# A change to a kernel

A Trainium2 kernel in raw Bass. Each change is traced through the code before it is run; then its result is given, and at the end why.

## The inputs

From the reference program:

~~~python
D_MODEL = 2048
BATCH = 1
SEQ = 128
DEPTH = 2
DEC_BATCH = 1
DEC_SEQ = 256
PAST_LEN = 128
GRID_W = 64
HEAD_DIM = 128
N_Q_HEADS = 12
N_KV_HEADS = 4
Q_PER_KV = N_Q_HEADS // N_KV_HEADS
ATTN_WIDTH = N_Q_HEADS * HEAD_DIM
KV_WIDTH = N_KV_HEADS * HEAD_DIM
WINDOW = 128
BLOCK = 128
ROPE_THETA = 10000.0
FOURIER_GROUPS = 4
FOURIER_WIDTH = D_MODEL // 4
FOURIER_GROUP_DIM = FOURIER_WIDTH // FOURIER_GROUPS
POOL_WINDOWS = (2, 4, 8, 16)
POOL_WIDTH = D_MODEL // 2
POOL_GROUP_DIM = POOL_WIDTH // len(POOL_WINDOWS)
SGU_HEADS = 4
SGU_WIDTH = D_MODEL // 2
SGU_GROUP_DIM = SGU_WIDTH // SGU_HEADS
SGU_CHUNK = 128
MIX_WIDTH = ATTN_WIDTH + FOURIER_WIDTH
IN_WIDTH = 2 * ATTN_WIDTH + 2 * KV_WIDTH + 2 * FOURIER_WIDTH
EVEN_SPLITS = (ATTN_WIDTH, ATTN_WIDTH + KV_WIDTH, ATTN_WIDTH + 2 * KV_WIDTH,
               2 * ATTN_WIDTH + 2 * KV_WIDTH, 2 * ATTN_WIDTH + 2 * KV_WIDTH + FOURIER_WIDTH)
N_ATTN_LAYERS = (DEPTH + 1) // 2
N_POOL_LAYERS = DEPTH // 2
EPS = 1e-6
def setup_inputs(seed: int = 0) -> dict:
    key = jax.random.key(seed)
    ks = jax.random.split(key, 18)
    f32 = jnp.float32
    nrm = lambda k, shp: jax.random.normal(k, shp, f32)
    d_inv = D_MODEL ** -0.5
    return {
        "x_prompt": nrm(ks[0], (BATCH, SEQ, D_MODEL)),
        "x_sample": nrm(ks[1], (DEC_BATCH, DEC_SEQ, D_MODEL)),
        "cache_k": nrm(ks[2], (DEC_BATCH, N_ATTN_LAYERS, PAST_LEN, N_KV_HEADS, HEAD_DIM)),
        "cache_v": nrm(ks[3], (DEC_BATCH, N_ATTN_LAYERS, PAST_LEN, N_KV_HEADS, HEAD_DIM)),
        "c": nrm(ks[4], (DEC_BATCH, D_MODEL)),
        "c_ctx": nrm(ks[5], (D_MODEL,)),
        "w_ada": nrm(ks[6], (DEPTH, D_MODEL, 3 * D_MODEL)) * (0.5 * d_inv),
        "b_ada": nrm(ks[7], (DEPTH, 3 * D_MODEL)) * 0.02,
        "norm_pre": 1.0 + 0.02 * nrm(ks[8], (DEPTH, D_MODEL)),
        "norm_post": 1.0 + 0.02 * nrm(ks[9], (DEPTH, D_MODEL)),
        "w_in": nrm(ks[10], (DEPTH, D_MODEL, IN_WIDTH)) * d_inv,
        "w_out": nrm(ks[11], (DEPTH, MIX_WIDTH, D_MODEL)) * (MIX_WIDTH ** -0.5),
        "attn_sink": 0.5 * nrm(ks[12], (N_ATTN_LAYERS, N_Q_HEADS)),
        "pool_w": nrm(ks[13], (N_POOL_LAYERS, len(POOL_WINDOWS), POOL_GROUP_DIM, POOL_GROUP_DIM)) * (POOL_GROUP_DIM ** -0.5),
        "pool_scale": 1.0 + 0.02 * nrm(ks[14], (N_POOL_LAYERS, POOL_WIDTH)),
        "sgu_norm": 1.0 + 0.02 * nrm(ks[15], (N_POOL_LAYERS, SGU_WIDTH)),
        "sgu_w": nrm(ks[16], (N_POOL_LAYERS, SGU_HEADS, SGU_CHUNK, SGU_CHUNK)) * (SGU_CHUNK ** -0.5),
        "sgu_b": 1.0 + 0.02 * nrm(ks[17], (N_POOL_LAYERS, SGU_HEADS, SGU_CHUNK)),
    }
def setup_inputs(seed=0):
    import zlib
    import numpy as np
    out = dict(_drawn_inputs(seed))
    spreads = {}
    factors = {'norm_pre': 2.951,
     'norm_post': 6.972,
     'attn_sink': 64.0,
     'pool_scale': 64.0,
     'sgu_norm': 58.352,
     'sgu_b': 61.271,
     'cache_k': 8.0,
     'cache_v': 8.0}
    for name, (base, spread) in spreads.items():
        noise = np.random.default_rng([zlib.crc32(name.encode()), seed]).standard_normal(out[name].shape)
        drawn = base * np.exp(spread * noise) if base else spread * noise
        out[name] = __import__('jax').numpy.asarray(drawn.astype(out[name].dtype))
    for name, factor in factors.items():
        out[name] = (out[name] * factor).astype(out[name].dtype)
    return out
~~~

## The kernel

This version passes the check below. Parts that the changes do not touch are left out, as marked.

~~~python
from contextlib import ExitStack
import concourse.bass as bass
from concourse import mybir
F32 = mybir.dt.float32
F32R = mybir.dt.float32r
BF16 = mybir.dt.bfloat16
ALU = mybir.AluOpType
ACT = mybir.ActivationFunctionType
AX = mybir.AxisListType
P = 128
D = 2048
TOKS = 3
NT = TOKS * P
KT = D // P
CW = 512
PIECES = 4
PIECE = D // PIECES
HEADS, KV_HEADS, HD = 12, 4, 128
Q_PER_KV = HEADS // KV_HEADS
ATT = HEADS * HD
EPS = 1e-6
SCALE = HD ** -0.5
WINDOWS = (2, 4, 8, 16)
GROUP = 256
HALF_F = P + 1
IN_CHUNKS = [
# ... lines 27 to 31 left out
N_IN = len(IN_CHUNKS[0])
N_OUT = D // CW
PER_LAYER = N_IN + N_OUT
CHUNKS = [(layer, kind, col) for layer in range(2)
          for kind, col in IN_CHUNKS[layer] + [("out", CW * j) for j in range(N_OUT)]]
NTH = [sum(x[:2] == CHUNKS[c][:2] for x in CHUNKS[:c]) for c in range(len(CHUNKS))]
ROPED = {"k": 0, "q": 1}
GATED = {"ga": 0, "gb": ATT, "gc": 0, "gd": 1024}
L1 = PER_LAYER
LAST = (L1 - 1,)
PAIRS = [(L1 + N_IN + 2 * n, L1 + N_IN + 2 * n + 1) for n in range(2)]
PAIR_OF = {c: p for p, pair in enumerate(PAIRS) for c in pair}
FIRST_PAIR, LAST_PAIR = PAIRS[0][0], len(PAIRS) - 1
PAIR_STEPS = 28
STEPS = [PAIR_STEPS if c in PAIR_OF else KT for c in range(len(CHUNKS))]
HALF_KT = KT // 2
UPS = HALF_KT // 2
PAIR_SEQ = [(op, u) for op in ("b11", "b21", "t1", "b22", "t2") for u in range(UPS)]
PAIR_SEQ += [("t3", 0), ("t3", 1), ("t4", 0), ("t3", 2), ("t3", 3), ("t4", 1), ("t4", 2), ("t4", 3)]
PAIR_SUMS = {"b11": (("W", "a1", True), ("X", "A11", True)), "b21": (("Z", "A12", True), ("W", "a2", False)),
             "t1": (("Y0", "H1", True),), "b22": (("V", "H5", True), ("Y1", "E", True)), "t2": (("X", "G", False),),
             "t3": (("V", "a1", False), ("S", "H3", True)), "t4": (("X", "A22", False),)}
PAIR_OUT = [(0, 0, "W", "b21"), (0, 1, "Z", "b21"), (1, 1, "Y1", "b22"), (1, 0, "V", "t3"), (1, 2, "S", "t3"),
            (0, 2, "X", "t4")]
KEPT_SUMS = (("X", "b11"), ("X", "t2"), ("S", "t3"))
KEEP_P1, KEEP_U2, KEEP_P7 = range(3)
JOINS = {1: 1, "rest": 2, 2: 3, 4: 4, 5: 5}
PAIR_END = (1, 0, 2)
END_ORDER = [(1, 0), (1, 1), (1, 2), (1, 3), (0, 0), (0, 1), (0, 2), (2, 0), (2, 1), (2, 2), (2, 3)]
LATE_SLOT = 3
X_PARTS = [(0, 6), (6, 12), (12, KT)]
TILE_KS = 6
TILE_ORDER = (1, 2, 0)
PLACE = {t: n for n, t in enumerate(TILE_ORDER)}
FINAL = TILE_ORDER[-1]
DIAG_KS = 4
SPLIT_KS = 3
TWO_ENGINES = (1, 2)
X_ORDER = [(TILE_ORDER[0], j) for j in (3, 0, 1, 2)] + [(t, j) for t in TILE_ORDER[1:] for j in (3, 0)]
X_ORDER += [(t, j) for j in (1, 2) for t in TILE_ORDER[1:]]
NTH_PIECE = {x: n for n, x in enumerate(X_ORDER)}
EARLY = D - PIECE
SHIFT_COL, SCALE_COL, GATE_COL = 0, 1, 2
BLOCKS = [(0, GATE_COL), (1, SCALE_COL), (1, SHIFT_COL), (1, GATE_COL)]
GATE_BLOCK = (0, 3)
SCALE_BLOCK, SHIFT_BLOCK = 1, 2
BIAS_ROW = {m: m for m in range(4)}
WEIGHT_ROW = {SCALE_BLOCK: 4, GATE_BLOCK[0]: 5, GATE_BLOCK[1]: 6}
GROUPS = 4
HALF_K = D // 2
WRING = 3
RAW = 4
OPEN_RAW = 2 * RAW
FIRST_RAW = 4
EXTRA_AT = 8
def first_slot(n):
    return n % FIRST_RAW if n < EXTRA_AT else (FIRST_RAW + n - EXTRA_AT) % (FIRST_RAW + 1)
def first_turn(n):
    return sum(first_slot(i) == first_slot(n) for i in range(n + 1))
FIRST = 3
GATE_AT = [(FIRST, s) for s in (10, 12, 14)]
GATE_AT += [(FIRST + 1, s) for s in (2, 4, 8, 10, 12, 14)] + [(FIRST + 2, s) for s in (4, 8, 10, 12, 14)]
GATE_AT += [(c, s) for c in range(FIRST + 3, FIRST + 6) for s in range(4, KT, 2)]
SHIFT_AT = [(FIRST + 6, 3 + 17 * n // 10) for n in range(2 * KT)]
DOT_BLOCKS = [(GATE_BLOCK[0], GATE_AT), (SHIFT_BLOCK, SHIFT_AT)]
DOT_TILES = [(m, j) for m, _ in DOT_BLOCKS for j in range(KT)]
NTH_TILE = {x: n for n, x in enumerate(DOT_TILES)}
DOT_SLOTS = 2
BEFORE_DFT = sum(c * KT + s < (FIRST + 4) * KT + KT - 2 for c, s in GATE_AT) // 2 + DOT_SLOTS
SCALE_AT = (7, 23, 39, 53, 67, 77, 89, 103)
LATE_LOADS = KT
VALUES_LAG = 2
KEPT, SPILLED = 0, (1, 2)
ROUNDS = KT // 2
STAGES = [[0], [1]] + [[2 * r, 2 * r + 1] for r in range(1, ROUNDS)]
STAGE_OF = {k: b for b, ks in enumerate(STAGES) for k in ks}
SLOTS = [2 * len(ks) for ks in STAGES]
VISITS = [2 if b < 3 else 1 for b in range(len(STAGES))]
PAIR = [SLOTS[b] // VISITS[b] for b in range(len(STAGES))]
def round_order(r):
    return (2, 0, 1) if r % 2 == 0 else (1, 0, 2)
OPENING = [(2, 0), (0, 0), (2, 1), (0, 1), (1, 0), (1, 1)]
OPENING += [(c, 2 * r + i) for r in range(1, ROUNDS) for c in round_order(r) for i in range(2)]
HALVES = [(c, r) for r in range(ROUNDS) for c in round_order(r)]
HALVES += [(c, h) for c in range(FIRST, len(CHUNKS)) for h in range(STEPS[c] // 2)]
NTH_HALF = {ch: n for n, ch in enumerate(HALVES)}
PAIR_HALF = NTH_HALF[FIRST_PAIR, 0]
def pair_half(p, op, u):
    return NTH_HALF[PAIRS[p][0], 0] + PAIR_SEQ.index((op, u))
def of_pair(half):
    c, h = HALVES[half]
    p = PAIR_OF[c]
    return (p, *PAIR_SEQ[half - NTH_HALF[PAIRS[p][0], 0]])
def w_slot(half):
    if half < PAIR_HALF:
        return half % WRING
    n = (half - PAIR_HALF) % (WRING + 1)
    return (PAIR_HALF + n) % WRING if n < WRING else LATE_SLOT
def w_before(half):
    return half - WRING if half < PAIR_HALF + WRING else half - WRING - 1
UNITS = [[(c, h)] for c, h in HALVES if c < FIRST]
UNITS += [[(c, h), (c, h + 1)] for c, h in HALVES if c >= FIRST and c not in PAIR_OF and h % 2 == 0]
NTH_UNIT = {ch: n for n, unit in enumerate(UNITS) for ch in unit}
STAYS = []
# ... lines 136 to 141 left out
NTH_STAY = {(c, k): n for n, (c, a, b) in enumerate(STAYS) for k in range(a, b + 1)}
def bank_set(c):
    return (c > 0) if c < FIRST else (c + 1) % 2
def head_units():
    return [(g, t, h) for g in range(HEADS // 4) for t in range(TOKS) for h in range(4)]
def timetable():
    at = {}
    def put(c, s, *entry):
        c, s = (c + s // KT, s % KT) if c not in PAIR_OF else (c + s // PAIR_STEPS, s % PAIR_STEPS)
        at.setdefault(("at", c, s), []).append(entry)
    def pre(c, *entry):
        at.setdefault(("pre", c), []).append(entry)
    def first(n, *entry):
        put(*OPENING[n], *entry)
    pre(0, "x_total")
    pre(0, "warm", OPENING[0][0], 14)
# ... lines 158 to 198 left out
    after = [NTH_HALF[L1, h] for h in range(2)]
# ... lines 200 to 240 left out
    put(L1, 1, "h_a", 2)
    put(L1, 1, "late_tile")
    put(L1, 1, "piece", FINAL, 1)
    put(L1, 1, "h_b", 2)
    put(L1, 1, "xn", 1, 1)
    put(L1, 3, "piece", TILE_ORDER[1], 2)
    put(L1, 3, "piece", FINAL, 2)
    put(L1, 4, "xn", 1, 2)
    put(L1, 6, "xn", 1, 3)
    for k in range(SPLIT_KS, KT):
        put(L1, k - 2 if k < 5 else k - 3, "h", 1, k)
    for c, (layer, kind, _) in enumerate(CHUNKS):
        nxt = c + 1
        if c in PAIR_OF:
            continue
        if kind == "out":
            for n in range(2):
                put(c, 3 + n, "gate_y", c, n)
            if c not in LAST:
                for t in range(TOKS):
                    put(nxt, t, "evac", c, t)
            continue
        step = {"k": 3, "q": 3, "vd": 2}.get(kind, 1)
        if c == KEPT:
            for t in range(TOKS):
                put(FIRST - 1, 14 + t // 2, "evac", c, t)
            continue
        if c == SPILLED[0]:
            first(-4, "evac", c, 1)
            first(-3, "turn", c, 0)
            first(-2, "evac", c, 2)
            first(-2, "turn", c, 1)
            put(FIRST, 0, "turn", c, 2)
            continue
        in_attention = False
        for t in range(TOKS):
            put(nxt, 2 * t + 1 if in_attention else step * t, "evac", c, t)
            if kind in ROPED:
                put(nxt, (step * t + 2) // 2 * 2 + 1, "turn", c, t)
            if kind == "vd":
                put(nxt, step * t + 1, "evac2", c, t)
                put(nxt, step * t + 5, "mix", c, t)
    begin = 4
    for n in range(HEADS * TOKS + VALUES_LAG):
        put(FIRST, begin + 2 * n, "attend", n)
        if 0 < n <= HEADS * TOKS:
            put(FIRST, begin + 2 * n, "turn_p", n - 1)
        if n < HEADS * TOKS:
            put(FIRST, begin + 2 * n, "exp", n)
    for g in range(HEADS // 4):
        put(FIRST, begin + 2 * (12 * g + 11) + 4, "denominator", g)
    for k in range(8):
        put(8, k, "o", 0, k)
        put(L1 + 5 + k // 4, 6 + k % 4, "o", 1, k)
        for layer in range(2):
            put(layer * L1 + N_IN, k + 1, "o", layer, 8 + k)
    for g in range(4):
        put(9, 3 + 3 * g, "dft_ctx", g)
        put(9, 4 + 3 * g, "dft_lat", g)
        put(9, 5 + 3 * g, "dft_ch", g)
        c, s = L1 + 1 + g // 2, 4 + 4 * (g % 2)
        for j in range(2):
            put(c, s + j, "pool", g, j)
            put(c, s + 2 + j, "pool_mix", g, j)
    for g in range(GROUPS):
        for i in range(2):
            put(FIRST, SCALE_AT[2 * g + i], "ada", g, i)
        put(FIRST, SCALE_AT[2 * g + 1] + 4, "ada_cols", g)
    for m, dots_at in DOT_BLOCKS:
        assert len(dots_at) == 2 * KT
        for n, (c, s) in enumerate(dots_at):
            put(c, s, "dot", m, n // 2, n % 2)
        put(c, s + 1, "mods", m)
    for i in range(LATE_LOADS):
        for n in range(4):
            put(L1 + 1, 2 * (4 * i + n) + 4 * (i // 8), "late_dot", i, n // 2, n % 2)
    put(L1 + 9, 5, "mods", GATE_BLOCK[1])
    put(10, 5, "mods", SCALE_BLOCK)
    pre(FIRST_PAIR, "round", PAIR_HALF + 2)
    pre(FIRST_PAIR, "split", PAIR_HALF + 2)
    put(L1 + 8, 8, "combine", "H3")
    for i, entry in ((9, "H1"), (10, "G"), (11, "E")):
        put(FIRST_PAIR, i, "combine", entry)
    for i, entry in ((11, "H1"), (13, "E"), (15, "H5"), (22, "G"), (34, "H3")):
        put(FIRST_PAIR, i, "round_combined", entry)
        put(FIRST_PAIR, i + 2, "split_combined", entry)
    for p, (c, _) in enumerate(PAIRS):
        for u in range(UPS):
            put(c, 19 + 2 * u, "sum", p, u)
        for i, n in ((8, 0), (14, 1), (10, 2)) if p else ((3, 0), (4, 1), (5, 2)):
            put(c, i, "pair_gate", p, n)
        put(c, 29, "pair_gate", p, 3)
        for i, n in ((9, KEEP_P1), (40, KEEP_U2), (50, KEEP_P7)):
            put(c, i, "keep", p, n)
        if p < LAST_PAIR:
            joins = (27, 1), (42, "rest"), (44, 2), (57, 4), (61, 5)
            squares = (22, 0), (31, 1), (47, 2), (52, 3), (60, 4), (64, 5)
            takes = (26, 0), (34, 1), (50, 2), (56, 3), (63, 4), (67, 5)
        else:
            joins = (27, 1), (41, "rest"), (42, 2), (51, 4)
            squares = (22, 0), (31, 1), (44, 2), (50, 3), (51, 4)
            takes = (26, 0), (34, 1), (46, 2), (52, 3), (53, 4)
        for what, steps in (("join", joins), ("square", squares), ("take", takes)):
            for i, n in steps:
                put(c, i, what, p, n)
    p, c = LAST_PAIR, PAIRS[-1][0]
    put(c, 14, "table_end")
    for i, t in ((35, 0), (36, 1)):
        put(c, i, "y_sum", t)
    put(c, 46, "y_end", 1)
    put(c, 47, "invert_end", 1)
    for i, j in ((47, 0), (48, 1), (50, 2), (50, 3)):
        put(c, i, "piece_end", 1, j)
    put(c, 52, "y_end", 0)
    put(c, 54, "invert_end", 0)
    put(c, 54, "piece_end", 0, 0)
    put(c, 55, "piece_end", 0, 1)
    put(c, 55, "scale_piece", 0, 3)
    pre(len(CHUNKS), "y_sum", 2)
    pre(len(CHUNKS), "join", p, 5)
    pre(len(CHUNKS), "square", p, 5)
    pre(len(CHUNKS), "piece_end", 0, 2)
    pre(len(CHUNKS), "take", p, 5)
    pre(len(CHUNKS), "y_end", 2)
    pre(len(CHUNKS), "invert_end", 2)
    for j in range(PIECES):
        pre(len(CHUNKS), "piece_end", 2, j)
    for layer, (c, s) in enumerate(((9, 6), (L1 + 9, 6))):
        put(c, s, "gate_turn", layer)
        put(c, s + 4, "gate_store", layer)
    return at
SIDE = {"first_ada", "first_cols", "h", "h_a", "h_b", "ada", "ada_cols", "gate_turn", "turn", "turn_p", "attend", "o", "dft_ctx", "dft_lat",
        "dft_ch", "pool", "pool_mix", "mix"}
def places():
    yield ("pre", 0)
    for c, s in OPENING:
        yield ("at", c, s)
    for c in range(FIRST, len(CHUNKS)):
        yield ("pre", c)
        for s in range(STEPS[c]):
            yield ("at", c, s)
    yield ("pre", len(CHUNKS))
def hybrid_step(nc, x_prompt, x_sample, x_turned, cond_cols, cond_flat, ada_first, first_cols, ada_tiles, ada_groups, ada_halves,
                mod_cols, w_in, w_out, cache_kt,
                cache_v, sink_units, pool_w, pool_scale, sgu_norm, sgu_wt, sgu_bt,
                identity, rope, window_mask, dft, pool_mats,
                y_prompt, y_sample, new_k, new_v):
    table = timetable()
    side = [e for p in places() for e in table.get(p, ()) if e[0] in SIDE]
    assert len(set(side)) == len(side)
    side_at, used = {}, [0, 0]
    last_ada = side.index(("first_ada", len(STAGES) - 1, VISITS[-1] - 1))
    attention = [n for n, e in enumerate(side) if e[0] == "attend"]
    b = 0
    for n, e in enumerate(side):
        if e[0] == "first_ada":
            b = 1
            if e[2]:
                side_at[e] = side_at["first_ada", e[1], 0]
                continue
        elif n < last_ada:
            b = 0
        elif attention[0] <= n <= attention[-1]:
            b = 0 if e[0] == "attend" else 1
        else:
            b = 1 - b
        side_at[e] = (b, used[b])
        used[b] += 1
    def opening_loads():
        yield from (("first_ada", 0, 0), ("first_ada", 0, 1), ("mm", 0), ("mm", 1))
        yield from (("first_ada", 1, 0), ("first_ada", 1, 1), ("mm", 2))
        yield from (("first_ada", 2, 0), ("first_ada", 2, 1), ("mm", 3), ("first_ada", 2, 2), ("first_ada", 2, 3))
        yield from (("mm", 4), ("mm", 5), ("first_ada", 3, 0))
        for b in range(3, len(STAGES)):
            for i in range(1, 4):
                yield ("mm", 3 * (b - 1) + i - 1)
                yield ("first_ada", b, i)
            if b + 1 < len(STAGES):
                yield ("first_ada", b + 1, 0)
# ... lines 420 to 440 left out
    OPEN_LOADS = sum(len(unit) == 1 for unit in UNITS)
# ... lines 442 to 451 left out
    with ExitStack() as ctx:
        place = [(nc.sbuf_base + 63) // 64 * 64]
        def tensor(name, shape, dt=F32, at=None):
            size = 4
            for n in shape:
                size *= n
            if at is None:
                at = place[0]
                place[0] += (size + 31) // 32 * 32
            return nc.alloc_sbuf_tensor_at(name, [P, *shape], dt, offset=at)
# ... lines 462 to 518 left out
        def in_area(name, shape, at):
            return tensor(name, shape, at=area + 4 * at)
# ... lines 521 to 556 left out
        gate_rows = nc.dram_tensor("gate_rows", (2, 2, D), F32).ap()
        cond_rows = nc.dram_tensor("cond_rows", (2, D), F32).ap()
        dot_slots = [dot_raw, dot_raw2]
        bank = [ctx.enter_context(nc.psum_tensor(f"bank{i}", [P, CW], F32)) for i in range(8)]
# ... lines 561 to 579 left out
        def acc(c, t):
            if c in PAIR_OF:
                p, role, _ = out_role[c, t]
                return bank[roles[p][role]]
            return bank[3 * bank_set(c) + t]
        def kept_place(p, n):
            i = 1 if n == KEEP_U2 else 0
            return kept_late[:, i, :] if p else mixed[:, i, D // 2:D // 2 + CW]
        full_of = {"H5": 0, "H3": 1, "H1": 2, "E": 3, "G": 4}
        nth_full = {"H3": 1, "H5": 2, "H1": 3, "G": 4, "E": 5}
        nth_combined = {"H1": 1, "E": 2, "H5": 3, "G": 4, "H3": 5}
        def combined(name, part):
            if name == "E":
                return o_low[:, part, :, 2 * P:NT]
            i = ("H1", "G", "H3").index(name)
            return h_op[:, part, 0:HALF_KT, i * P:(i + 1) * P]
        def combined_slice(name, part, j):
            if name == "H5":
                return h5_lo[j // 4][:, j % 4, :] if part else h5_hi[:, j, :]
            return combined(name, part)[:, j, :]
        def w_parts(half):
            i = w_slot(half)
            return (w_late[:, 0, :, :], w_late[:, 1, :, :]) if i == LATE_SLOT else (w_hi[:, i, :, :], w_lo[:, i, :, :])
        def sem(name):
            return ctx.enter_context(nc.semaphore(name))
# ... lines 605 to 642 left out
        lo_ready = sem("lo_ready")
# ... lines 644 to 678 left out
        vn_ready = sem("vn_ready")
        grown_a = [sem(f"grown_a{u}") for u in range(UPS)]
        grown_c = [sem(f"grown_c{u}") for u in range(UPS)]
        kept = sem("kept")
        joined = sem("joined")
        taken = sem("taken")
        t2_summed = sem("t2_summed")
        combined_full = sem("combined_full")
        combined_hi = sem("combined_hi")
# ... lines 688 to 691 left out
        def side_bank(e):
            return bank[6 + side_at[e][0]]
        def wait_full(eng, *e):
            eng.wait_ge(side_full[side_at[e][0]], side_at[e][1] + 1)
        def wait_free(eng, *e):
            eng.wait_ge(side_free[side_at[e][0]], side_at[e][1] + 1)
        def filled(ins, e):
            ins.then_inc(side_full[side_at[e][0]], 1)
        def freed(ins, e):
            ins.then_inc(side_free[side_at[e][0]], 1)
        def wait_acc(eng, c, t):
            if c in PAIR_OF:
                eng.wait_ge(taken, nth_take[c, t] + 1)
            elif CHUNKS[c][1] in ROPED:
                eng.wait_ge(roped_ready, nth_roped[c, t] + 1)
            else:
                if c in LAST:
                    t = PLACE[t]
                before = sum(CHUNKS[b][1] not in ROPED and bank_set(b) == bank_set(c) for b in range(c))
                eng.wait_ge(acc_free[bank_set(c)], TOKS * before + t + 1)
        def wait_chunk(eng, c):
            eng.wait_ge(mm_done, NTH_HALF[c, KT // 2 - 1] + 1)
        def wait_stage(eng, p, op):
            eng.wait_ge(mm_done, pair_half(p, op, UPS - 1) + 1)
        def wait_kept(eng, p, n):
            eng.wait_ge(kept, len(KEPT_SUMS) * p + n + 1)
        def wait_joined(eng, p, n):
            eng.wait_ge(joined, len(JOINS) * p + JOINS[n])
        def wait_tile(eng, c, t):
            if t != FINAL:
                eng.wait_ge(y_done, (TOKS - 1) * LAST.index(c) + PLACE[t] + 1)
            else:
                wait_chunk(eng, c)
        def wait_spilled(eng, n, t):
            eng.wait_ge(spilled, TOKS * n + t + 1)
        def wait_load(eng, *what):
            n = nth_load[what]
            if n < OPEN_LOADS:
                eng.wait_ge(open_in[n % OPEN_RAW], 16 * (n // OPEN_RAW + 1))
            else:
                n -= OPEN_LOADS
                eng.wait_ge(raw_in[n % RAW], 16 * (n // RAW + 1))
        def half_ahead(p):
            if p[0] == "at" and p[2] % 2 and not (p[1] in LAST and p[2] > KT - TILE_KS):
                half = NTH_HALF[p[1], p[2] // 2] + (3 if p[1] in PAIR_OF else 2)
                return half if half < len(HALVES) else None
        def pair_source(p, op, u):
            start = {"b21": "b21", "b22": "b22", "t3": "b22"}.get(op, "b11")
            return raw[:, pair_slot[p, start, u // 2], u % 2 * 2 * CW:(u % 2 + 1) * 2 * CW]
        def wait_pair_source(eng, p, op, u):
            if op[0] == "b":
                eng.wait_ge(raw_in[pair_slot[p, op, u // 2]], 16 * pair_turn[p, op, u // 2])
            elif op == "t3":
                eng.wait_ge(grown_c[u], 16 * (p + 1))
            elif op == "t2":
                eng.wait_ge(t2_summed, UPS * p + u + 1)
            else:
                eng.wait_ge(grown_a[u], 16 * (2 * p + ("t1", "t4").index(op) + 1))
        def half_source(half):
            if half >= PAIR_HALF:
                return pair_source(*of_pair(half))
            u = NTH_UNIT[HALVES[half]]
            n = nth_load["mm", u]
            if n < OPEN_LOADS:
                return open_raw[:, n % OPEN_RAW, :]
            i = UNITS[u].index(HALVES[half])
            return raw[:, n % RAW, i * 2 * CW:(i + 1) * 2 * CW]
        def wait_h(eng, layer, k):
            eng.wait_ge(h_ready, layer * KT + k + 1)
        def wait_piece(eng, t, j):
            eng.wait_ge(x_ready, NTH_PIECE[t, j] + 1)
        def nth_op(kind, layer, k):
            return 2 * KT * layer + (KT if kind == "o" else 0) + k
# ... lines 765 to 777 left out
        def gate_of(layer, k):
            kinds = (("ga", "gb"), ("gc", "gd"))[layer]
            col = k * P
            for c, (at_layer, kind, _) in enumerate(CHUNKS):
                if at_layer == layer and kind in kinds and GATED[kind] + CW * NTH[c] == col // CW * CW:
                    return c
        def sq_place(c, t):
            j = CHUNKS[c][2] // CW
            return {2: 3, 3: 2}.get(j, j) if t == TOKS - 1 else j
        block = ctx.enter_context(nc.Block())
        @block.sync
        def _(sp):
            for i, (a, b) in enumerate(X_PARTS):
                sp.dma_start(x_t[:, a:b, :], x_turned[:, a:b, :]).then_inc(x_in[i], 16)
            def wait_used(old):
                if old[0] == "mm":
                    sp.wait_ge(lo_ready, NTH_HALF[UNITS[old[1]][-1]] + 1)
                elif old[0] == "late":
                    sp.wait_ge(late_dotted, 4 * (old[1] + 1))
                elif old[2] % 2 == 0:
                    sp.wait_ge(ada_done, 2 * old[1] + old[2] // 2 + 1)
                else:
                    wait_full(sp, "ada", old[1], old[2] // 2)
            for what in loads:
                if what[0] == "first_ada":
# ... lines 803 to 811 left out
                    b, i = what[1:]
                    sp.dma_start(first_place[first_slot(n)], ada_first[sum(SLOTS[:b]) + i])\
                        .then_inc(first_raw_in[first_slot(n)], 16)
                    continue
# ... lines 816 to 839 left out
            for p, (c, _) in enumerate(PAIRS):
                layer, _, col = CHUNKS[c]
                for op in ("b11", "b21", "b22"):
                    for v in range(2):
# ... lines 844 to 846 left out
                        elif p:
                            sp.wait_ge(lo_ready, pair_half(p - 1, "t3" if op == "b11" else "t4", 2 * v + 1) + 1)
                        else:
                            wait_used(ring[len(ring) - RAW + 2 * (op == "b21") + v])
# ... lines 851 to 853 left out
            def store_piece(t, j):
                dst = y_prompt[0] if t == 0 else y_sample[0, (t - 1) * P:t * P, :]
                cols = slice(j * PIECE, (j + 1) * PIECE)
                sp.dma_start(dst[:, cols], x[:, t, cols]).then_inc(stored, 16)
            for n, (t, j) in enumerate(END_ORDER):
                sp.wait_ge(x_ready, len(X_ORDER) + n + 1)
                store_piece(t, j)
                if (t, j) == (2, 0):
                    sp.wait_ge(piece_added, 1)
                    store_piece(0, 3)
            sp.wait_ge(stored, 16 * TOKS * PIECES)
            sp.wait_ge(k_stored, 16)
            sp.wait_ge(v_stored, 16)
        @block.gpsimd
        def _(pool):
            pool.memset(cond[:, :, :], 0.0).then_inc(cleared, 1)
            pool.memset(eps[:, :], EPS).then_inc(cleared, 1)
            pool.memset(ones[:, :], 1.0).then_inc(cleared, 1)
            def load_tiles(first, last):
                for n in range(first, last):
                    m, j = DOT_TILES[n]
                    slot = n % DOT_SLOTS
                    if n >= DOT_SLOTS:
                        pool.wait_ge(dotted, 2 * (n - DOT_SLOTS + 1))
                    pool.dma_start(dot_slots[slot][:, :], ada_tiles[n // KT, j]).then_inc(dot_in[slot], 16)
            def load_half(i):
                if i == 0:
                    pool.wait_ge(x_crossed, TOKS)
                    pool.wait_ge(x_parts, 2 * TOKS)
                else:
                    pool.wait_ge(late_dotted, 4 * LATE_LOADS // 2)
                pool.dma_start(cond_half[:, :, :],
                               cond_rows[:, i * HALF_K:(i + 1) * HALF_K].partition_broadcast(P)).then_inc(half_in, 16)
            def load_pool_w(g):
                if g >= 2:
                    wait_full(pool, "pool_mix", g - 2, 1)
                pool.dma_start(pool_w_sb[:, g % 2, :, :],
                               pool_w[0, g].rearrange("(a p) n -> p a n", p=P))\
                    .then_inc(pool_w_in[g % 2], 16)
            pool.dma_start(ident[:, :], identity).then_inc(const_in, 16)
            pool.dma_start(first_c[:, :, :], first_cols).then_inc(first_in, 16)
            pool.dma_start(cond_fl[:, :], cond_flat).then_inc(cond_fl_in, 16)
            wait_h(pool, 0, 0)
            pool.dma_start(mod_c[:, :, :], mod_cols).then_inc(mod_in, 16)
            wait_full(pool, "first_ada", len(STAGES) - 1, 0)
            pool.dma_start(rope_sb[:, :, :, :], rope).then_inc(attn_in, 16)
            pool.dma_start(mask_sb[:, :, :], window_mask).then_inc(attn_in, 16)
            pool.dma_start(cache_k_sb[:, :, :], cache_kt).then_inc(attn_in, 16)
            pool.dma_start(cache_v_sb[:, :], cache_v).then_inc(attn_in, 16)
            pool.dma_start(sinks[:, :], sink_units.partition_broadcast(P)).then_inc(attn_in, 16)
            wait_spilled(pool, NTH_STAY[SPILLED[0], KT - 1], 0)
            pool.dma_start(new_k, partial[:, 0, 0, :]).then_inc(k_stored, 16)
            wait_acc(pool, v_chunk, 0)
            pool.dma_start(new_v, v_nat[:, 0, :]).then_inc(v_stored, 16)
            wait_h(pool, 0, KT - 1)
            load_tiles(0, DOT_SLOTS)
            pool.wait_ge(roped_ready, nth_roped[SPILLED[1], TOKS - 1] + 1)
            wait_full(pool, "turn", SPILLED[1], 0)
            pool.wait_ge(k_stored, 16)
            pool.wait_ge(cond_saved, 16)
            pool.dma_start(cond_sb[:, :, :], cond_rows.partition_broadcast(P)).then_inc(cond_rows_in, 16)
            load_tiles(DOT_SLOTS, BEFORE_DFT)
            wait_full(pool, "attend", len(units) + VALUES_LAG - 1)
            pool.dma_start(dft_sb[:, :], dft).then_inc(dft_in, 16)
            load_tiles(BEFORE_DFT, 2 * KT)
            pool.wait_ge(dotted, 2 * len(DOT_TILES))
            for t in range(TOKS):
                src = x_prompt[0] if t == 0 else x_sample[0, (t - 1) * P:t * P, :]
                pool.dma_start(x[:, t, :], src).then_inc(x_again, 16)
            wait_full(pool, "dft_ch", 3)
            pool.dma_start(pool_m[:, :], pool_mats).then_inc(pool_in, 16)
            pool.dma_start(pool_s[:, :], pool_scale.partition_broadcast(P)).then_inc(pool_in, 16)
            pool.dma_start(sgu_w_sb[:, :, :], sgu_wt).then_inc(pool_in, 16)
            pool.dma_start(sgu_b_sb[:, :], sgu_bt).then_inc(pool_in, 16)
            for g in range(2):
                load_pool_w(g)
            load_half(0)
            for g in range(2, 4):
                load_pool_w(g)
            wait_free(pool, "pool_mix", 3, 1)
            wait_free(pool, "pool_mix", 3, 0)
            pool.dma_start(sgu_n[:, :], sgu_norm.partition_broadcast(P)).then_inc(sgu_in, 16)
            load_half(1)
            def add_weights(p, op, u):
                source, side, low = {"t1": ("b11", 1, 0), "t3": ("b22", 1, 0), "t4": ("t2", 0, HALF_KT)}[op]
                pool.wait_ge(lo_ready, pair_half(p, source, u) + 1)
                layer, _, col = CHUNKS[PAIRS[p][side]]
                k = low + 2 * u
                pool.dma_start(pair_source(p, op, u), w_out[layer, col // CW][:, k * CW:(k + 2) * CW],
                               accum_op=ALU.add).then_inc((grown_c if op == "t3" else grown_a)[u], 16)
            for p in range(len(PAIRS)):
                for u in range(UPS):
                    add_weights(p, "t1", u)
                for u in range(UPS):
                    add_weights(p, "t3", u)
                for u in range(UPS):
                    add_weights(p, "t4", u)
            cols = slice(3 * PIECE, 4 * PIECE)
            pool.wait_ge(piece_scaled, 1)
            pool.tensor_tensor(x[:, 0, cols], x[:, 0, cols], mixed[:, 0, cols], ALU.add).then_inc(piece_added, 1)
        @block.tensor
        def _(pe):
            def operand(layer, kind, part, k, t):
                src = o_low if kind == "out" and k < 8 else h_op
                return src[:, part, k, t * P:(t + 1) * P]
            def tile_steps(c, t):
                layer, kind, _ = CHUNKS[c]
                out = acc(c, t)[:, :]
                for k in range(KT - TILE_KS, KT):
                    half = NTH_HALF[c, k // 2]
                    if k % 2 == 0:
                        pe.wait_ge(lo_ready, half + 1)
                    hi, lo = (w[:, k % 2, :] for w in w_parts(half))
                    pe.matmul(out, operand(layer, kind, 0, k, t), hi, start=False, stop=False)
                    pe.matmul(out, operand(layer, kind, 0, k, t), lo, start=False, stop=False)
                    last = pe.matmul(out, operand(layer, kind, 1, k, t), hi, start=False, stop=k == KT - 1)
                    if t == FINAL and k % 2:
                        last.then_inc(mm_done, 1)
                if t != FINAL:
                    last.then_inc(y_done, 1)
            def pair_operand(name, part, j):
                if name in nth_combined:
                    return combined_slice(name, part, j)
                k = j + (HALF_KT if name[-1] == "2" else 0)
                t = 0 if name[0] == "a" else int(name[1])
                return operand(1, "out", part, k, t)
            def pair_step(c, s):
                half = NTH_HALF[c, s // 2]
                p, op, u = of_pair(half)
                sums = PAIR_SUMS[op]
                if s % 2 == 0:
                    pe.wait_ge(lo_ready, half + 1)
                if len(sums) == 2:
                    work = [(sums[s % 2], j) for j in (2 * u, 2 * u + 1)]
                else:
                    work = [(sums[0], 2 * u + s % 2)]
                for (role, name, begins), j in work:
                    if j == 0:
                        if begins:
                            if holder[p, role][0] == "rest":
                                wait_joined(pe, *holder[p, role][::-1])
                            else:
                                wait_acc(pe, *holder[p, role])
                        else:
                            n = {("X", "t2"): KEEP_P1, ("X", "t4"): KEEP_U2}.get((role, op))
                            if n is not None:
                                wait_kept(pe, p, n)
                        if name in nth_combined:
                            pe.wait_ge(combined_ready, nth_combined[name])
                    if p == 0 and op in ("b11", "b21"):
                        wait_free(pe, "o", 1, j + (HALF_KT if op == "b21" else 0))
                    out = bank[roles[p][role]][:, :]
                    hi, lo = (w[:, j % 2, :] for w in w_parts(half))
                    pe.matmul(out, pair_operand(name, 0, j), hi, start=begins and j == 0, stop=False, skip_group_check=True)
                    pe.matmul(out, pair_operand(name, 0, j), lo, start=False, stop=False, skip_group_check=True)
                    last = pe.matmul(out, pair_operand(name, 1, j), hi, start=False, stop=j == HALF_KT - 1,
                                     skip_group_check=True)
                if s % 2:
                    last.then_inc(mm_done, 1)
            def k_step(c, k):
                if c in PAIR_OF:
                    pair_step(c, k)
                    return
                layer, kind, _ = CHUNKS[c]
                half = NTH_HALF[c, k // 2]
                if k == 0 and c == FIRST:
                    wait_acc(pe, KEPT, TOKS - 1)
                if k == 0 and c == FIRST + 1:
                    wait_spilled(pe, len(STAYS) - 1, TOKS - 1)
                if k == 0 and c > FIRST + 1:
                    wait_acc(pe, c - 2, TOKS - 1)
                begin, end = 0, KT - 1
# ... lines 1026 to 1058 left out
            def late_tile():
                half = NTH_HALF[L1, 0]
                out = acc(L1, FINAL)[:, :]
                for k in range(2):
                    wait_h(pe, 1, k)
                    hi, lo = (w[:, k, :] for w in w_parts(half))
                    pe.matmul(out, operand(1, "uc", 0, k, FINAL), hi, start=k == 0, stop=False)
                    pe.matmul(out, operand(1, "uc", 0, k, FINAL), lo, start=False, stop=False)
                    last = pe.matmul(out, operand(1, "uc", 1, k, FINAL), hi, start=False, stop=False)
                last.then_inc(mm_done, 1)
            def warm_products(c, count):
                pe.wait_ge(const_in, 16)
                if c > FIRST:
                    wait_acc(pe, c - 2, TOKS - 1)
                for _ in range(count):
                    pe.matmul(acc(c, TOKS - 1)[:, 0:P], ident[:, :], ident[:, :], start=True, stop=True)
            def column_x(i):
                pe.wait_ge(cleared, 3)
                pe.wait_ge(x_summed, i + 1)
                for t in range(TOKS):
                    last = pe.matmul(acc(KEPT, 0)[:, 2 * t:2 * t + 2], x_sums[:, i, t * P:(t + 1) * P], ones[:, 0:2],
                                     start=i == t == 0, stop=i == len(X_PARTS) - 1, skip_group_check=True)
                last.then_inc(x_totalled, 1)
            def spread_x():
                for t in range(TOKS):
                    pe.wait_ge(x_inverted, t + 1)
                    last = pe.matmul(acc(KEPT, 1)[:, t * P:(t + 1) * P], ones[:, :], x_diag[:, t, :],
                                     start=True, stop=True)
                last.then_inc(x_spread, 1)
# ... lines 1088 to 1269 left out
        def _(act):
            own = [0]
            def then_own(ins):
                own[0] += 1
                ins.then_inc(act_own, 1)
                act.wait_ge(act_own, own[0])
            def round_half(half):
                if half >= PAIR_HALF:
                    wait_pair_source(act, *of_pair(half))
                else:
                    wait_load(act, "mm", NTH_UNIT[HALVES[half]])
                if half == PAIR_HALF + WRING:
                    act.wait_ge(late_dotted, 4 * LATE_LOADS)
                elif half >= WRING:
                    act.wait_ge(mm_done, w_before(half) + 1)
                src = half_source(half)
                act.activation(w_parts(half)[0].rearrange("p k n -> p (k n)"), src, ACT.Copy).then_inc(hi_ready, 1)
            def norm_x():
                for i, (a, b) in enumerate(X_PARTS):
                    act.wait_ge(x_in[i], 16)
                    act.activation(x_sq[:, a:b, :], x_t[:, a:b, :], ACT.Square).then_inc(x_squared, 1)
                act.activation(junk[:, 0:1], eps[:, :], ACT.Sqrt)
                act.wait_ge(x_totalled, len(X_PARTS))
                act.activation(stat[:, 6, :], acc(KEPT, 0)[:, 0:2 * TOKS].rearrange("p (t n) -> p t n", n=2)[:, :, 0],
                               ACT.Sqrt, scale=1.0 / D, bias=eps[:, :]).then_inc(x_root, 1)
            def norm_piece(j):
                act.wait_ge(diag_ready, PLACE[TOKS - 1] + 1)
                wait_piece(act, TOKS - 1, j)
                cols = slice(j * PIECE, (j + 1) * PIECE)
                act.activation(mixed[:, TOKS - 1, cols], x[:, TOKS - 1, cols], ACT.Copy,
                               scale=stat[:, 7, TOKS - 1:TOKS]).then_inc(xn_act, 1)
            def square_y(c, t):
                n = TOKS * nth_out[c] + (PLACE[t] if c in LAST else t)
                j = CHUNKS[c][2] // CW
                if n:
                    act.wait_ge(y_squared, n)
                if c in LAST:
                    wait_tile(act, c, t)
                else:
                    wait_chunk(act, c)
                act.activation(y_junk, acc(c, t)[:, :], ACT.Square, accum_out=sq[:, t, j:j + 1])\
                    .then_inc(y_squared, 1)
            def square_pair(p, i):
                side, t, _, op = PAIR_OUT[i]
                c = PAIRS[p][side]
                act.wait_ge(y_squared, TOKS * N_OUT + nth_take[c, t])
                if i in JOINS:
                    wait_joined(act, p, i)
                else:
                    wait_stage(act, p, op)
                act.activation(y_junk, acc(c, t)[:, :], ACT.Square,
                               accum_out=sq[:, t, sq_place(c, t):sq_place(c, t) + 1]).then_inc(y_squared, 1)
            def keep_values(e):
                g, t, i = units[e[1] - VALUES_LAG]
                h = 4 * g + i
                return act.activation(mixed[:, t, h * HD:(h + 1) * HD], side_bank(e)[:, NT:NT + HD], ACT.Copy)
            def part(e):
# ... lines 1327 to 1395 left out
                elif what == "round_combined":
                    act.wait_ge(combined_full, nth_full[e[1]])
                    act.activation(h5_hi[:, :, :] if e[1] == "H5" else combined(e[1], 0), o_full[:, full_of[e[1]], :, :], ACT.Copy).then_inc(combined_hi, 1)
                elif what == "keep":
                    p, n = e[1:]
# ... lines 1401 to 1407 left out
                elif what == "pair_gate":
# ... lines 1409 to 1415 left out
                    elif n == 0:
                        wait_acc(act, FIRST_PAIR - 1, TOKS - 1)
                        act.wait_ge(gate_stored, 16 * (layer + 1))
                    act.dma_start(ada_row[:, :] if n == 2 else silu[:, n_cond, :],
# ... lines 1420 to 1429 left out
                elif what == "table_end":
                    act.wait_ge(y_squared, TOKS * N_OUT + len(PAIR_OUT) * LAST_PAIR)
                    then_own(act.activation(junk[:, 0:1], eps[:, :], ACT.Sqrt))
                elif what == "y_end":
# ... lines 1434 to 1587 left out
        def _(dve):
            own = [0]
            def then_own(ins):
                own[0] += 1
                ins.then_inc(dve_own, 1)
                dve.wait_ge(dve_own, own[0])
            def split_half(half):
                dve.wait_ge(hi_ready, half + 1)
                src = half_source(half)
                hi, lo = (w.rearrange("p k n -> p (k n)") for w in w_parts(half))
                dve.tensor_tensor(lo, src, hi.bitcast(F32), ALU.subtract).then_inc(lo_ready, 1)
            def weigh_row(product, tile, cond_row, total):
                return dve.scalar_tensor_tensor(out=product, in0=tile, scalar=1.0, in1=cond_row,
                                                op0=ALU.mult, op1=ALU.mult, accum_out=total)
            def norm_piece(j):
                cols = slice(j * PIECE, (j + 1) * PIECE)
                for t in range(TOKS - 1):
                    wait_piece(dve, t, j)
                    dve.tensor_scalar(mixed[:, t, cols], x[:, t, cols], stat[:, 7, t:t + 1], None, ALU.mult)\
                        .then_inc(xn_ready, 1)
            def y_mix(c, t):
                n_cond = min(t, 1)
                dve.wait_ge(gate_in[n_cond], 16 * (nth_out[c] + 1))
                dve.wait_ge(y_squared, TOKS * nth_out[c] + PLACE[t] + 1)
                col = CHUNKS[c][2]
                dve.tensor_tensor(mixed[:, t, col:col + CW], acc(c, t)[:, :], silu[:, n_cond, :], ALU.mult)\
                    .then_inc(acc_free[bank_set(c)], 1)
            def add_piece(t, j):
                cols = slice(j * PIECE, (j + 1) * PIECE)
                dve.scalar_tensor_tensor(out=x[:, t, cols], in0=mixed[:, t, cols], scalar=stat[:, 3, t:t + 1],
                                         in1=x[:, t, cols], op0=ALU.mult, op1=ALU.add).then_inc(x_ready, 1)
            def invert_y(layer, t):
                if layer:
                    wait_acc(dve, PAIRS[-1][t < 2], t)
                else:
                    wait_acc(dve, LAST[0], t)
                dve.wait_ge(y_root, TOKS + PAIR_END.index(t) + 1 if layer else PLACE[t] + 1)
                then_own(dve.reciprocal(stat[:, 3, t:t + 1], stat[:, 2, t:t + 1]))
            def residual_end(t):
                invert_y(0, t)
                dve.wait_ge(x_again, 16 * TOKS)
                add_piece(t, PIECES - 1)
            def rest_of_mean(t):
                dve.wait_ge(x_parts, 2 * (PLACE[t] + 1))
                dve.wait_ge(x_crossed, PLACE[t] + 1)
                inverse, mean = stat[:, 3, t:t + 1], stat[:, 12, t:t + 1]
                then_own(dve.tensor_scalar(mean, stat[:, 10, t:t + 1], inverse, stat[:, 11, t:t + 1], ALU.mult, ALU.add))
                then_own(dve.tensor_scalar(mean, mean, inverse, stat[:, 9, t:t + 1], ALU.mult, ALU.add))
                dve.tensor_scalar(mean, mean, 0.0, EPS, ALU.max, ALU.add).then_inc(x_var, 1)
# ... lines 1637 to 1663 left out
            def part(e):
# ... lines 1665 to 1718 left out
                    def both(row):
                        return first_c[:, row, ks].unsqueeze(2).to_broadcast([P, n_, 2])
# ... lines 1721 to 1785 left out
                    def both(row):
                        return mod_c[:, row, :].unsqueeze(1).to_broadcast([P, 2, KT])
# ... lines 1788 to 1841 left out
                elif what == "combine":
# ... lines 1843 to 1856 left out
                    ins.then_inc(combined_full, 1)
                elif what == "split_combined":
                    dve.wait_ge(combined_hi, nth_combined[e[1]])
                    full = o_full[:, full_of[e[1]], :, :]
                    if e[1] == "H5":
                        for i in range(2):
                            ks = slice(4 * i, 4 * i + 4)
# ... lines 1864 to 1866 left out
                    else:
                        dve.tensor_tensor(combined(e[1], 1), full, combined(e[1], 0).bitcast(F32), ALU.subtract)\
                            .then_inc(combined_ready, 1)
                elif what == "sum":
                    p, u = e[1:]
                    wait_pair_source(dve, p, "b22", u)
                    dve.wait_ge(lo_ready, pair_half(p, "t1", u) + 1)
                    grown = pair_source(p, "t2", u)
                    dve.tensor_tensor(grown, grown, pair_source(p, "b22", u), ALU.add).then_inc(t2_summed, 1)
                elif what == "join":
                    p, n = e[1:]
# ... lines 1878 to 2095 left out
    def cos_sin(n):
        a = 2 * np.pi * (np.outer(np.arange(n), np.arange(n)) % n) / n
        return np.cos(a) / np.sqrt(n), np.sin(a) / np.sqrt(n)
# ... lines 2099 to 2103 left out
    def pool(length, window):
        at = np.arange(length)
        lo, hi = np.clip(at - window // 2, 0, length), np.clip(at + window // 2, 0, length)
        src = np.arange(length)[:, None]
        return ((src >= lo) & (src < hi)) / (hi - lo) - (src == at)
# ... lines 2109 to 2115 left out
def kernel(x_prompt, x_sample, cache_k, cache_v, c, c_ctx, w_ada, b_ada, norm_pre, norm_post, w_in, w_out,
# ... lines 2117 to 2120 left out
    def block(m):
        layer, third = BLOCKS[m]
        return a["w_ada"][layer, :, D * third:D * (third + 1)]
    def columns(row):
        return row.reshape(KT, P).T
    def tiles(m):
        return block(m).T.reshape(KT, P, D)
    def groups(m):
        w = block(m).reshape(GROUPS, KT // GROUPS, P, GROUPS, CW)
        return w.transpose(3, 0, 2, 1, 4).reshape(GROUPS, GROUPS, P, D)
    def halves(m):
        w = block(m).T.reshape(KT // 2, 2, P, 2, HALF_K)
        return w.transpose(3, 0, 2, 1, 4).reshape(2, KT // 2, P, D)
    def packed_chunks(w):
        layers, _, cols = w.shape
        return w.reshape(layers, KT, P, cols // CW, CW).transpose(0, 3, 2, 1, 4).reshape(layers, cols // CW, P, KT * CW)
    def packed_stage(b):
        ks, width = KT // SLOTS[b], P * len(STAGES[b])
        thirds = a["w_ada"][0].reshape(SLOTS[b], ks, P, 3, D)[:, :, :, [SCALE_COL, SHIFT_COL]]
        cols = thirds[..., STAGES[b][0] * P:STAGES[b][0] * P + width]
        return cols.transpose(0, 2, 1, 3, 4).reshape(SLOTS[b], P, D)
# ... lines 2142 to 2170 left out
    for name, v in arrays.items():
        v = np.ascontiguousarray(v)
        feed[f"in_{name}"] = v
        aps[name] = nc.dram_tensor(f"in_{name}", v.shape, mybir.dt.from_np(v.dtype), kind="ExternalInput").ap()
    for name, shape in outs.items():
        aps[name] = nc.dram_tensor(f"out_{name}", shape, F32, kind="ExternalOutput").ap()
# ... lines 2177 to 2182 left out
~~~

## The check

Each version is built for the chip and then run in the instruction-level simulator with its race detector on. The run must end, and the outputs must be finite and agree with the reference within bounds. A version can fail by a data race, a semaphore race, a deadlock, NaN or inf, wrong values, a read of memory that it has not written, or a refusal by the build. The simulator fills memory that was never written with NaN and refuses most reads of bytes that still belong to an earlier tile.

## Change 1, to the kernel above

~~~diff
--- before.py
+++ after.py
@@ -323,10 +323,10 @@
         put(FIRST_PAIR, i, "combine", entry)
     for i, entry in ((11, "H1"), (13, "E"), (15, "H5"), (22, "G"), (34, "H3")):
         put(FIRST_PAIR, i, "round_combined", entry)
-        put(FIRST_PAIR, i + 2, "split_combined", entry)
+        put(FIRST_PAIR, i + (3 if entry == "H5" else 2), "split_combined", entry)
     for p, (c, _) in enumerate(PAIRS):
         for u in range(UPS):
-            put(c, 19 + 2 * u, "sum", p, u)
+            put(c, 19 + (1 if p < LAST_PAIR else 0) + 2 * u, "sum", p, u)
         for i, n in ((8, 0), (14, 1), (10, 2)) if p else ((3, 0), (4, 1), (5, 2)):
             put(c, i, "pair_gate", p, n)
         put(c, 29, "pair_gate", p, 3)
~~~

### Trace

1. The diff, hunk by hunk.
 - `split_combined` for "H5" moves from pair step 17 to 18; the others stay at `i + 2`. It reads `o_full` and `h5_hi`, writes `h5_lo`, waits on `combined_hi`, and feeds the `combined_ready` count.
 - `sum` for p = 0 moves from 19 + 2u to 20 + 2u; p = 1 stays. It reads and writes the `raw` slots of b11 and b22, and increments `t2_summed`. No bank, shape or allocation changes.

2. Positions. `UPS` = 8 // 2 = 4, so `PAIR_SEQ` gives halves 0–3 for b11, 4–7 for b21, 8–11 for t1, 12–15 for b22 and 16–19 for t2, then 8 mixed halves of t3 and t4. `half_ahead` returns `p[2] // 2 + 3` at odd steps. Half 8 (t1, 0) is thus prepared at step 11, half 12 (b22, 0) at 19, half 13 at 21, half 15 at 25, and half 16 (t2, 0) at 27.

3. H5 split. Could the count `combined_ready` change order? The entries now come at 13 (H1), 15 (E), 18 (H5), 24 (G) and 36 (H3), which matches `nth_combined` 1, 2, 3, 4, 5. The wait `dve.wait_ge(combined_hi, nth_combined[e[1]])` asks for 3, and the ACT entries at 11, 13, 15 supply it.

4. Could the tensor engine wait for H5 in a cycle? H5 is first used by b22 at step 24, behind `pe.wait_ge(combined_ready, nth_combined[name])`. Before step 18, DVE prepares half 11 at step 17. Its ACT rounding needs `mm_done` for half 7, a b21 half, which does not use H5. No cycle arises here. The body of the H5 branch is partly left out, but its place among DVE entries remains before the first use.

5. Sum, the waits forward. For p = 0 the entries fall at 20, 22, 24 and 26. Each waits `lo_ready, pair_half(p, "t1", u) + 1`; those halves are split by DVE at 11, 13, 15 and 17, so they precede the sum. The consumer, `eng.wait_ge(t2_summed, UPS * p + u + 1)`, first runs on ACT at step 27 for u = 0 and at 33 for u = 3. The sums still precede it, so a deadlock does not arise.

6. Sum, the b22 operand. Who next writes `pair_source(p, "b22", u)`? In `pair_source`, "t3" maps to "b22", so t3 and b22 share the same bytes. `add_weights(p, "t3", u)` on GpSimd executes `pool.wait_ge(lo_ready, pair_half(p, source, u) + 1)` with source "b22", then issues a DMA with `accum_op=ALU.add` into that address. So the release for overwriting b22 is only its own split.

7. Does that release come after the sum? For u = 0, `split_half(12)` belongs to step 19 and the sum now belongs to step 20. Whichever way entries and halves are ordered inside a step, step 19 precedes step 20. The increment on `lo_ready` can therefore fire before the sum starts. The same holds for u = 1 (split 21, sum 22), u = 2 (23, 24) and u = 3 (25, 26). In the earlier table both fell in the same odd step, so a sum emitted ahead of the split was covered by the split's increment.

8. Can another wait hold the DMA back? GpSimd first runs the four t1 additions, which wait on `lo_ready` for b11, halves 0–3, all earlier. The t3 addition then has only the `lo_ready` wait. `t2_summed` is waited on by the rounding and split users of t2, never by `add_weights`. `grown_c` is incremented by the DMA and guards its readers, not the sum. The t4 additions depend on t2 splits but come after all t3 additions in the queue. Nothing orders the sum's read before the accumulating write.

9. Consequence. `dve.tensor_tensor(grown, grown, pair_source(p, "b22", u), ALU.add)` reads 2 × 512 floats per partition while the DMA may be rewriting them. The Trainium skill's DMA page states that an accumulating DMA reads its destination and writes it later with nothing holding the bytes. If the write lands first, the t2 weights include an extra `w_out` term; if it lands later, the numbers survive, but the pair of accesses remains unordered.

10. The other side of the sum: b11's grown slot is written by the t1 DMA, whose completion is observed before its split, and later by t4, which waits on the t2 split. Those accesses stay ordered. For p = 1, the sum times are unchanged.

11. Weighing. The H5 move closes through the 3, 4, 5 count order and its lead of six steps. The sum move leaves four read/write pairs at p = 0 with no ordering edge, on every schedule; wrong values are only possible, depending on DMA timing. The forecast is a data race between the DVE sum and the t3 accumulating DMA on the b22 raw bytes.

Verdict before the run: it fails with a data race (chance of passing: 4 in 100).

### Result

The version failed with a data race.

~~~text
RaceCondition: Single-core race (core 0)
WRITE(raw_68) without proper synchronization with prior op READ(raw_68) which is DVE instruction #867, but this WRITE is only synchronized with DVE instructions through #866. The current op is SDMA packets on SWDGE queue 0 (qPoolDynamic) engines 0,1,2,3,4,5,6,7,8,9,10,11,12,13,14,15 (#63 on engine 0).
Prior Instruction I-10034 : DVE TensorTensor wait:S[lo_ready]>=201 out=[dt.float32@raw_68_set:[[8192, 128], [1, 1024]]] in=[dt.float32@raw_68_set:[[8192, 128], [1, 1024]], dt.float32@raw_68_set+4096:[[8192, 128], [1, 1024]]] op=AluOpType.add  update:S[t2_summed]++1
Current Instruction I-638 :  PL DMACopy wait:S[lo_ready]>=205 out=[dt.float32@raw_68_set+4096:[[8192, 128], [1, 1024]]] in=[dt.float32@in_w_out_set+5242880:[[8192, 128], [1, 1024]]] queue=qPoolDynamic mode=Copy oob_is_err=True cce_op=AluOpType.add single_packet=False ant_dge_precooked=False  update:S[grown_c0]+=16
~~~

## Trying a fix

Steps 6 to 8 found this fault. I-10034, DVE #867, is the sum for p = 0, u = 0; I-638 is its t3 addition. The addition's count 205 covers the b22 split, hence only #866. It also needs `t2_summed`, while `lo_ready` stays for the split.

~~~diff
--- before.py
+++ after.py
@@ -938,4 +938,6 @@
                 source, side, low = {"t1": ("b11", 1, 0), "t3": ("b22", 1, 0), "t4": ("t2", 0, HALF_KT)}[op]
                 pool.wait_ge(lo_ready, pair_half(p, source, u) + 1)
+                if op == "t3":
+                    pool.wait_ge(t2_summed, UPS * p + u + 1)
                 layer, _, col = CHUNKS[PAIRS[p][side]]
                 k = low + 2 * u
~~~

Count `UPS * p + u + 1` is reached exactly by the sum that reads the bytes, for all eight t3 additions, and DVE makes every increment in order. The risk is a cycle: at p = 0 the sums stand at steps 20 to 26 and need only b22 loads and t1 splits, while t3 halves are first prepared at step 35. No cycle arises. What remains is a hidden fault around the moved H5 split, whose body is left out. Chance of passing: 93 in 100.

The patched version passed the check.

The run confirms that the `t2_summed` wait closes the reported race and deadlocks nothing; the patched version was not run on a chip. It cures the fault with both moves kept, and gives up only the unsafe overlap of sum and t3 addition. For p = 1 the wait was not tested alone. The forecast's "whose body is left out" goes too far: the H5 split's wait and loop are printed, and only its instructions are left out.

## Why change 1 failed

The deciding rule comes from the code and the message: an increment covers only instructions up to the one that bears it. Before the change, sum and split shared an odd step. The loop is left out, but likely the sum was emitted first, so the later split's increment covered it.

A chip can be harmed (not run): by the Trainium skill's DMA page nothing holds an accumulating DMA's destination, so the sum may read weights already grown.

The trace in hindsight. The trace's forecast was right. Steps 6 and 7 decided it, and they hold. The message confirms u = 0; the other three are likely.

Step 8 is false in "waited on by the rounding and split users of t2": `split_half` waits on `hi_ready`, and only `round_half` reaches the `t2_summed` wait through `wait_pair_source`. The finding stands. Step 1 overstates "reads and writes the `raw` slots of b11 and b22": the sum reads both but writes only `grown`, the b11 bytes.

Step 7's account of the earlier table rests on a left-out loop, which the step does not say; its words "a sum emitted ahead of the split" only hint at it. Step 4 leaned on a partly printed H5 branch. The patched version passes with the H5 move kept, which settles that doubt for the simulator.

To carry over. When an instruction that reads a shared buffer moves later in an engine's stream, check whether the buffer's next writer still waits on an increment that comes after the reader, its own or a later one, or only on a neighbour's increment that used to come after the reader.
